# A change to a kernel

A Trainium2 kernel in raw Bass. Each change is traced through the code before it is run; then its result is given, and at the end why.

## The inputs

From the reference program:

~~~python
D_MODEL = 1024
BATCH = 1
SEQ = 512
DEPTH = 2
HEAD_DIM = 64
N_GROUPS = D_MODEL // HEAD_DIM
N_MEM_HEADS = 4
N_MIX_HEADS = N_GROUPS - N_MEM_HEADS
D_MIX = N_MIX_HEADS * HEAD_DIM
D_MEM = N_MEM_HEADS * HEAD_DIM
CHUNK = 128
Q_BLOCK = 128
N_MEM_TOKENS = 256
D_FF = 4 * D_MODEL
N_A_LAYERS = DEPTH - DEPTH // 2
N_B_LAYERS = DEPTH // 2
DN_ALPHA = (2 * DEPTH) ** 0.25
DN_BETA = (8 * DEPTH) ** -0.25
LN_EPS = 1e-5
kernel_name = "yoco_gmlp_fox_memory_hybrid"
_drawn_inputs = setup_inputs
def setup_inputs(seed: int = 0) -> dict:
    key = jax.random.key(seed)
    ks = jax.random.split(key, 20)
    f32 = jnp.float32
    d = D_MODEL
    nrm = lambda k, shp: jax.random.normal(k, shp, f32)
    x = nrm(ks[0], (BATCH, SEQ, d))
    mem = nrm(ks[1], (BATCH, N_MEM_TOKENS, d))
    a_w_in = nrm(ks[2], (N_A_LAYERS, d, 2 * D_MIX + D_MEM)) * d ** -0.5
    a_sgu_ln_g = 1.0 + 0.02 * nrm(ks[3], (N_A_LAYERS, D_MIX))
    a_sgu_ln_b = 0.02 * nrm(ks[4], (N_A_LAYERS, D_MIX))
    a_w_s = nrm(ks[5], (N_A_LAYERS, N_MIX_HEADS, CHUNK, CHUNK)) * (0.5 * CHUNK ** -0.5)
    a_b_s = 1.0 + 0.02 * nrm(ks[6], (N_A_LAYERS, N_MIX_HEADS, CHUNK))
    kv_wk = nrm(ks[7], (d, D_MIX)) * d ** -0.5
    kv_wv = nrm(ks[8], (d, D_MIX)) * d ** -0.5 * DN_BETA
    kv_wf = nrm(ks[9], (d, N_MIX_HEADS)) * d ** -0.5
    kv_w = jnp.concatenate([kv_wk, kv_wv, kv_wf], axis=-1)
    kv_b_f = jnp.linspace(1.0, 6.0, N_MIX_HEADS, dtype=f32) + 0.01 * nrm(ks[10], (N_MIX_HEADS,))
    b_w_q = nrm(ks[11], (N_B_LAYERS, d, D_MIX + D_MEM)) * d ** -0.5
    mk = nrm(ks[12], (DEPTH, d, D_MEM)) * d ** -0.5
    mv = nrm(ks[13], (DEPTH, d, D_MEM)) * d ** -0.5 * DN_BETA
    mem_w_kv = jnp.concatenate([mk, mv], axis=-1)
    w_o = nrm(ks[14], (DEPTH, D_MIX + D_MEM, d)) * (D_MIX + D_MEM) ** -0.5 * DN_BETA
    ln_g = 1.0 + 0.02 * nrm(ks[15], (DEPTH, 2, d))
    ln_b = 0.02 * nrm(ks[16], (DEPTH, 2, d))
    w_up = nrm(ks[17], (DEPTH, d, D_FF)) * d ** -0.5
    w_down = nrm(ks[18], (DEPTH, D_FF, d)) * D_FF ** -0.5 * DN_BETA
    return {"x": x, "mem": mem, "a_w_in": a_w_in, "a_sgu_ln_g": a_sgu_ln_g,
            "a_sgu_ln_b": a_sgu_ln_b, "a_w_s": a_w_s, "a_b_s": a_b_s,
            "kv_w": kv_w, "kv_b_f": kv_b_f, "b_w_q": b_w_q, "mem_w_kv": mem_w_kv,
            "w_o": w_o, "ln_g": ln_g, "ln_b": ln_b, "w_up": w_up, "w_down": w_down}
def setup_inputs(seed=0):
    import zlib
    import numpy as np
    out = dict(_drawn_inputs(seed))
    spreads = {}
    factors = {'mem': 4.469, 'a_sgu_ln_g': 28.711, 'a_sgu_ln_b': 29.714, 'a_b_s': 8.0, 'mem_w_kv': 3.627}
    for name, (base, spread) in spreads.items():
        noise = np.random.default_rng([zlib.crc32(name.encode()), seed]).standard_normal(out[name].shape)
        drawn = base * np.exp(spread * noise) if base else spread * noise
        out[name] = __import__('jax').numpy.asarray(drawn.astype(out[name].dtype))
    for name, factor in factors.items():
        out[name] = (out[name] * factor).astype(out[name].dtype)
    return out
~~~

## The kernel

This version passes the check below. Parts that the changes do not touch are left out, as marked.

~~~python
from contextlib import ExitStack
import concourse.bass as bass
from concourse import mybir
from concourse.alu_op_type import AluOpType as ALU
ACT = mybir.ActivationFunctionType
AX = mybir.AxisListType
F32 = mybir.dt.float32
F32R = mybir.dt.float32r
P = 128
HALF = P // 2
MASKED = -1.0e37
LN_EPS = 1e-5
class Pos:
    def __init__(self, base, trip=None, step=0):
        self.base, self.trip, self.step = base, trip, step
    def at(self, off=0, mul=1):
        n = self.base * mul + off
        return n if self.trip is None else self.trip * (self.step * mul) + n
    def half(self, off=0):
        n = (self.base + off) // 2
        return n if self.trip is None else self.trip * (self.step // 2) + n
    def plus(self, off):
        return Pos(self.base + off, self.trip, self.step)
    def times(self, mul, off=0):
        return Pos(self.base * mul + off, self.trip, self.step * mul)
    @property
    def slot(self):
        return self.base % 2
# ... lines 29 to 31 left out
def trunk_kernel(nc, x, mem, a_w_in, a_sgu_ln_g, a_sgu_ln_b, a_w_s, a_b_s, kv_w, kv_b_f, b_w_q,
                 mem_w_kv, w_o, ln_g, ln_b, norms, w_up, w_down, out):
    _, T, D = out.shape
    M = mem.shape[2]
    KT = D // P
    TT = T // P
    MT = M // P
    HEADS = a_w_s.shape[1]
    PAIRS = HEADS // 2
    DMIX = HEADS * HALF
    MEMPAIRS = (D - DMIX) // P
# ... lines 43 to 48 left out
    G_MEM = [[0, 1, 2, 3], [30, 31, 82, 83]]
# ... lines 50 to 58 left out
    B_FOX, G_FOX = 96, 86
# ... lines 60 to 69 left out
    STEP_A, STEP_B, STEP_FOX, STEP_LAST = 0, 2, 3, 8
    T_MV = 16
# ... lines 72 to 77 left out
    H_MV = 16
# ... lines 79 to 81 left out
    with ctx:
        def psum(name):
            return ctx.enter_context(nc.psum_tensor(name, [P, 512], F32))
        def sem(name):
            return ctx.enter_context(nc.semaphore(name))
        base = [(nc.sbuf_base + 63) // 64 * 64]
        def put(name, shape, dtype, offset=None):
            size = 4
            for n in shape[1:]:
                size *= n
            if offset is None:
                offset = base[0]
                base[0] += (size + 63) // 64 * 64
            assert offset + size <= nc.sbuf_usable_end, (name, offset + size)
            return nc.alloc_sbuf_tensor_at(name, shape, dtype, offset=offset)
        K1 = 1024
# ... lines 98 to 100 left out
        w_hi = put("w_hi", [P, 2, KT, P], F32R)
        w_lo = put("w_lo", [P, 2, KT, P], F32R)
        x32 = put("x32", [P, KT, T], F32)
        w_raw = put("w_raw", [P, 2, KT, P], F32)
# ... lines 105 to 112 stand in the diff
        causal = put("causal", [P, T], F32)
        head_rows = put("head_rows", [P, PAIRS], F32)
        eps_one = put("eps_one", [P, 2], F32)
# ... lines 116 to 120 left out
        sgu_stats = put("sgu_stats", [P, TT, PAIRS // 2, 6], F32)
# ... lines 122 to 131 left out
        mix_hi = put("mix_hi", [P, KT, T], F32R, top)
        mix_lo = put("mix_lo", [P, KT, T], F32R, top + 16 * K1)
        qm = put("qm", [P, 2 * MEMPAIRS, T], F32R, top + 32 * K1)
        A0 = top + 40 * K1
# ... lines 136 to 148 left out
        memt_hi = put("memt_hi", [P, KT, M], F32R, top)
        memt_lo = put("memt_lo", [P, KT, M], F32R, top + 8 * K1)
        mem_raw = put("mem_raw", [P, KT, M], F32, top + 16 * K1)
        open_hi = put("open_hi", [P, OPEN - 2, KT, P], F32R, A0)
        open_raw = put("open_raw", [P, OPEN - 2, KT, P], F32, A0 + 24 * K1)
        open_lo = put("open_lo", [P, OPEN - 2, KT, P], F32R, A0 + 40 * K1)
        ws_raw = put("ws_raw", [P, HEADS, P], F32, top + 22 * K1)
        qs = put("qs", [P, 2, 2, T], F32R, A0)
# ... lines 157 to 164 stand in the diff
        pm_hi = put("pm_hi", [P, 2, MT, T], F32R, B0)
        pm_lo = put("pm_lo", [P, 2, MT, T], F32R, B0 + 10 * K1)
        pn_hi = put("pn_hi", [P, 2, MT, T], F32R, top)
        pn_lo = put("pn_lo", [P, 2, MT, T], F32R, top + 16 * K1)
# ... lines 169 to 193 left out
        low = L0 + 12 * K1 + 512
# ... lines 195 to 216 left out
        proj = [psum("proj0"), psum("proj1")]
        sc = [psum("sc0"), psum("sc1")]
        tr = [psum("tr0"), psum("tr1")]
        pv = [psum("pv0"), psum("pv1")]
# ... lines 221 to 226 left out
        proj_free = [sem("proj_free0"), sem("proj_free1")]
# ... lines 228 to 238 left out
        mv_hi_ready, mk_copied = sem("mv_hi_ready"), sem("mk_copied")
# ... lines 240 to 252 left out
        pv_done, mix_hi_ready, mix_ready = sem("pv_done"), sem("mix_hi_ready"), sem("mix_ready")
        vt_done, vt_hi, vt_ready = sem("vt_done"), sem("vt_hi"), sem("vt_ready")
# ... lines 255 to 258 left out
        relu_sq, h_hi_ready, h_ready = sem("relu_sq"), sem("h_hi_ready"), sem("h_ready")
        shift_ready, shift_done, shifted = sem("shift_ready"), sem("shift_done"), sem("shifted")
        shift_out, pre_shifted = sem("shift_out"), sem("pre_shifted")
        sq_ready, sum_added, sq_added = sem("sq_ready"), sem("sum_added"), sem("sq_added")
# ... lines 263 to 268 stand in the diff
        row_done, y_centred = sem("row_done"), sem("y_centred")
        y_done, y_stored = sem("y_done"), sem("y_stored")
        out_landed = sem("out_landed")
        def down_parts(k):
# ... lines 273 to 328 left out
        def x32_tile(j):
            if j.trip is None:
                return x32[:, j.base, :]
            return x32[:, bass.ds(j.at(), 1), :].rearrange("p a t -> p (a t)")
# ... lines 333 to 338 stand in the diff
            return s.times(8, T_STEP[s.base >= STEP_B] + u)
        def hi_index(s, u):
            return s.times(8, H_STEP[s.base >= STEP_B] + u)
        def fox(s):
            return STEP_FOX <= s.base <= STEP_LAST
        def double(s):
            return s.trip is None and s.base == STEP_B
        def step_kind(s):
            return s.plus(-STEP_FOX) if fox(s) else s
        def ahead(s):
            return s.trip is None and s.base in (STEP_B, STEP_LAST)
        def step_tile(s):
            return step_kind(s).at() if fox(s) else PAIRS + step_kind(s).at()
        def keys(s, u):
            return u % TT + 1 if fox(s) else 2 * MT if double(s) else MT
        def values_bank(s):
            return sc[1] if s is not None and double(s) else pv[0]
        def own_rows(head):
            return slice(head * HALF, (head + 1) * HALF)
        def other_rows(head):
            return own_rows(1 - head)
# ... lines 360 to 378 left out
        def _(sp):
# ... lines 380 to 461 left out
            rows = out[0].rearrange("(t p) d -> p t d", p=P)
# ... lines 463 to 469 left out
        def _(pe):
            def products(target, terms, start=True, stop=True):
                for n, (lhs, rhs) in enumerate(terms):
                    last = pe.matmul(target, lhs, rhs, start=start and n == 0,
                                     stop=stop and n == len(terms) - 1)
                return last
# ... lines 476 to 478 left out
            def project(b, g, hi, lo, columns=T, order=range(KT), ready=None, parts=(0, KT),
                        start=True, stop=True, shifted=False):
                bank = up_bank(g)
# ... lines 482 to 495 left out
            def project_part(b, g, hi, lo, h, order=range(KT), parts=(0, KT), start=True, stop=True, shifted=False):
                own = tokens(h)
                for n in range(*parts):
                    k = order[n]
                    if n == 0:
                        pe.wait_ge(w_split, b.at(1))
                        if start:
                            wait(pe, proj_free[g.slot], g.half())
# ... lines 504 to 511 left out
            def turned(bank, pieces):
                at = 0
                for piece in pieces:
                    rows, n = piece.shape[0], piece.shape[-1]
# ... lines 516 to 518 left out
            def transposes(t, pieces):
                wait(pe, tr_free, t.at(-1))
                turned(tr[t.slot], pieces).then_inc(tr_done, 1)
            def first_projection():
                bank = proj[0][:, 0:M]
                for half in range(2):
                    tiles = range(half * KT // 2, (half + 1) * KT // 2)
# ... lines 526 to 544 left out
            def by_passes(b, g, bank, passes):
                wait(pe, proj_free[g.slot], g.half())
# ... lines 547 to 553 left out
            def opening_projection(b, g, hi, lo, hi_there=None, lo_there=None, columns=T):
                wh, wl = weights(b)
                tiles = range(KT)
# ... lines 557 to 560 left out
            def natural_values(m):
                b, g = B_MEM[0][2], Pos(G_MEM[0][2 + m])
                here = slice(m * P, (m + 1) * P)
                bank = proj[g.slot][:, 0:M].rearrange("p (c n) -> p c n", c=2)
                tiles = range(KT)
# ... lines 566 to 569 left out
            def memory_values():
                for c in range(2, 4):
                    g = Pos(G_MEM[1][c])
                    pe.wait_ge(proj_free[g.slot], g.half(2))
                transposes(Pos(T_MV), [v_tmp[:, c, m * P:(m + 1) * P] for m in range(MT) for c in range(2)])
            def scores(s, u):
# ... lines 576 to 578 left out
                bank = sc[u % 2]
                if fox(s):
                    c = step_kind(s).slot
                    if u == 0:
                        g = step_kind(s).times(3, G_FOX)
                        for q in (g, g.plus(1)):
                            pe.wait_ge(proj_free[q.slot], Pos(q.base, q.trip, q.step).half(2))
# ... lines 586 to 588 left out
                    if u == 1 and s.base == STEP_FOX:
                        pe.wait_ge(vt_ready, step_kind(s).at(1))
                    products(bank[:, 0:n], [(qc[:, c, head, here], kc[:, c, head, 0:n])], stop=False)
                    last = products(bank[:, 0:n], [(qs[:, c, head, here], ks[:, c, head, 0:n])], start=False)
                elif double(s):
                    if u == 0:
                        for q in range(MEMPAIRS):
                            pe.wait_ge(proj_free[q], (G_BQ + q) // 2 + 1)
# ... lines 597 to 599 left out
                else:
                    own = step_kind(s).at(head, 2)
                    if u == 0 and s.base == STEP_A:
                        for q in range(MEMPAIRS):
                            pe.wait_ge(proj_free[q], (G_AQ + q) // 2 + 1)
                    last = products(bank[:, 0:n], [(qm[:, own, here], mk_rest[:, own, :]), (qm[:, own, here], mk_twice[:, own, :])])
                last.then_inc(sc_done, 1)
            def turn(s, u):
# ... lines 608 to 624 stand in the diff
                g = Pos(G_AV + n)
                pe.wait_ge(proj_free[g.slot], g.half(2))
                wait(pe, z_out, (0, 0, 1, 2, 4, 3)[n])
                wait(pe, mix_ready, (0, 0, 1, 2, 2, 3)[n])
                for t in range(TT):
                    last = pe.transpose(pv[Z_BANK[n]][:, t * P:(t + 1) * P], v_tmp[:, g.slot, t * P:(t + 1) * P], ident[:, :])
                last.then_inc(z_turned, 1)
            def attend(s, head):
# ... lines 633 to 635 left out
                if s.trip is None and s.base < STEP_B:
                    pe.wait_ge(z_out, (1, 2, 3, 5)[2 * s.base + head])
                pe.wait_ge(tr_free, tr_index(s, head * TT + TT - 1).at(1))
                wait(pe, mix_ready, s.at(head - 1, 2))
                c = step_kind(s).slot
                if fox(s) and head == 0:
                    pe.wait_ge(vt_ready, step_kind(s).at(1))
# ... lines 643 to 654 stand in the diff
                pe.wait_ge(proj_free[g.slot], g.half(2))
                if double(s):
                    pe.wait_ge(exp_done, s.at(8, 8))
                else:
                    pe.wait_ge(mix_ready, s.at(1, 2))
                for t in range(TT):
                    last = pe.transpose(values_bank(s)[:, t * P:(t + 1) * P], v_tmp[:, g.slot, t * P:(t + 1) * P], ident[:, :])
# ... lines 662 to 695 left out
            def project_two(b, g, n, between=None):
                blocks = (b, g), (b.plus(1), g.plus(1))
                def high(c, k, h):
                    (u, q), own = blocks[c], tokens(h)
                    wh, wl = weights(u)
                    if k == 0 and h == 0:
                        pe.wait_ge(w_split, u.at(1))
                        if up_bank(q) is proj[q.slot]:
                            wait(pe, proj_free[q.slot], q.half())
                    pe.wait_ge(x_hi_ready, KT * (2 * n + 1 + h) + k + 1)
                    products(up_bank(q)[:, own], [(wh[:, k], x_hi[:, k, own]), (wl[:, k], x_hi[:, k, own])], k == 0, False)
                def low(c, k, h):
# ... lines 708 to 735 left out
            def out_start(layer, c, n):
                def ready(n):
                    if layer:
                        pe.wait_ge(mix_ready, 2 * STEP_B + n + 1 if n < 2 else 2 * (STEP_FOX + n - 2) + 2)
                    elif n < 2:
                        pe.wait_ge(mix_ready, 2 * n + 2)
# ... lines 742 to 764 left out
            def shift_sum(n):
                pe.wait_ge(shift_ready, n + 1)
                products(sc[0][:, :], [(ones_r[:, :], shift_in[:, :])]).then_inc(shift_done, 1)
# ... lines 768 to 890 left out
            def spatial_gate():
# ... lines 892 to 894 left out
                for j in range(PAIRS):
                    both = slice(2 * j, 2 * j + 2)
# ... lines 897 to 921 left out
            def cumulate():
# ... lines 923 to 925 left out
                pe.wait_ge(exp_done, 8 * STEP_B + 7)
# ... lines 927 to 947 left out
            pe.wait_ge(mk_copied, 2 * MEMPAIRS)
# ... lines 949 to 990 left out
        def _(act):
            def prepare(b):
# ... lines 993 to 996 left out
                act.copy(weights(b)[0], raw(b)).then_inc(w_hi_ready, 1)
            def prepare_row(k):
# ... lines 999 to 1004 left out
                act.copy(down_parts(k)[0], w_raw[:, b.slot].rearrange("p k n -> p (k n)")).then_inc(w_hi_ready, 1)
            def turned_hi(t, target, source=None):
                act.wait_ge(tr_done, t.at(1))
                act.copy(target, tr[t.slot][:, :] if source is None else source).then_inc(tr_hi, 1)
# ... lines 1009 to 1016 left out
            def plain(b, g, target, function=ACT.Copy):
                act.wait_ge(w_used, b.at(1))
                act.activation(target, up_bank(g)[:, 0:target.shape[-1]], function).then_inc(proj_free[g.slot], 1)
            def memory_hi(n):
                pair = slice(2 * n, 2 * n + 2)
                act.wait_ge(mem_landed[n // 2], 16)
                act.copy(memt_hi[:, pair], mem_raw[:, pair]).then_inc(mem_hi_ready, 1)
            def memory_projection(layer, c):
                b, g = Pos(B_MEM[layer][c]), Pos(G_MEM[layer][c])
                if c < 2:
                    halves(b, g, [mk_twice[own_rows(head), 2 * c + head, :] for head in range(2)],
                           [mk_twice[other_rows(head), 2 * c + head, :] for head in range(2)] if layer else None)
                else:
# ... lines 1030 to 1038 stand in the diff
                n = keys(s, u) * P
                if ahead(s) and u >= 2:
                    act.wait_ge(tr_done, tr_index(s, u - 2).at(1))
                act.wait_ge(max_done, s.at(u + 1, 8))
                if double(s):
                    for head in range(2):
                        own, column = slice(head * M, (head + 1) * M), slice(2 * u + head, 2 * u + head + 1)
# ... lines 1046 to 1049 left out
                act.activation(probs[:, u % 2, 0:n], sc[u % 2][:, 0:n], ACT.Exp, bias=neg_max[:, u:u + 1],
                               scale=-1.0 if fox(s) else 1.0, accum_out=row_sum[:, u:u + 1]).then_inc(exp_done, 1)
            def turned_probs(s, u):
                n, t = keys(s, u), tr_index(s, u)
                turned_hi(t, turned_places(s, u)[0],
                          tr[t.slot][:, 0:n * P].rearrange("p (j t) -> p j t", j=n))
            def attended(s, head):
                rows = slice(head * HALF, (head + 1) * HALF)
                act.wait_ge(pv_done, s.at(head + 1, 2))
                if double(s):
                    for part in range(2):
                        last = act.copy(mix_hi[own_rows(part), PAIRS + head, :], pv[part][own_rows(part), :])
                    last.then_inc(mix_hi_ready, 1)
# ... lines 1063 to 1068 stand in the diff
                plain(b, g, v_tmp[:, g.slot, :])
            def cum_rows(pair):
                act.wait_ge(f_step, 6)
                for head in range(2):
                    rows = other_rows(head)
                    last = act.activation(kc[rows, pair.slot, head, :], cum[rows, :].bitcast(F32), ACT.Copy,
                                          scale=head_rows[rows, pair.base:pair.base + 1])
                last.then_inc(row_ready, 1)
            def fox_head(b, g, c, head):
                j, rows = (g.base - G_FOX) // 3 % 2, own_rows(head)
# ... lines 1079 to 1081 left out
            def pair_step(s, b=None, g=None, values=None, early=None, lead=None):
# ... lines 1083 to 1115 left out
                if double(s):
                    act.wait_ge(cum_done, 1)
                    act.copy(cum[:, :], sc[0][:, :]).then_inc(f_act, 1)
# ... lines 1119 to 1122 left out
                if b is not None:
                    step_projection(s, b.plus(2), g.plus(2), 2)
                if early is not None:
                    cum_rows(values)
# ... lines 1127 to 1133 stand in the diff
                else:
                    act.wait_ge(proj_free[g.slot], g.half(2))
                    wait(act, sq_added, j.at(ADD0[n] - 1))
                act.activation(square[:, j.slot, :], x32_tile(j), ACT.Square).then_inc(sq_ready, 1)
            def part_squares(n, j, h):
                g, own = part_g(n, h, j), tokens(h)
                act.wait_ge(proj_free[g.slot], g.half(2))
                act.wait_ge(sq_added, added(n, j - 2, h if j - 2 >= WHOLE[n] else None))
                act.activation(square[:, j % 2, own], x32[:, j, own], ACT.Square).then_inc(sq_ready, 1)
            def shift_source(n, g):
                act.wait_ge(proj_free[g % 2], g // 2 + 1)
                act.copy(shift_in[:, :], x32[:, 0]).then_inc(shift_ready, 1)
# ... lines 1146 to 1149 left out
            def finish(n, h, tiles):
                own, m = tokens(h), 2 * n + h
                for k in tiles:
                    if shared(h, k):
                        act.wait_ge(fin_shared, shared_at(n, k))
                        act.copy(x_hi[:, k, own], x32[:, k, own]).then_inc(x_hi_ready, 1)
# ... lines 1156 to 1162 left out
                    else:
                        act.activation(x32[:, k, own], x32[:, k, own], ACT.Identity, **gain).then_inc(fin_ready, 1)
                        act.wait_ge(fin_ready, fin_at(n, h, k))
                        act.copy(x_hi[:, k, own], x32[:, k, own]).then_inc(x_hi_ready, 1)
            def feed_forward(layer):
                for half in range(2):
                    def up(tile):
# ... lines 1170 to 1175 left out
                        act.wait_ge(proj_free[g.slot], g.half(2))
# ... lines 1177 to 1280 left out
            act.wait_ge(z_out, PAIRS)
            for n in range(TT):
                act.activation(z_nat[:, n], z_nat[:, n], ACT.Gelu_apprx_tanh).then_inc(z_gelu, 1)
            for c in range(PAIRS):
# ... lines 1285 to 1287 left out
                if c == 0:
# ... lines 1289 to 1291 left out
                    act.copy(bs_rows[:, :, :], bs_raw[:, :, :]).then_inc(bs_hi, 1)
                elif c in (2, 3):
                    act.wait_ge(zg_ready, TT)
                    for j in range(3 * (c - 2), 3 * (c - 1)):
                        act.copy(z_hi[:, j], z_nat[:, :, j * P:(j + 1) * P]).then_inc(z_hi_ready, 1)
                if c in (1, 3, 4):
# ... lines 1298 to 1300 left out
                    act.copy(ws_hi[:, four], ws_raw[:, four]).then_inc(ws_hi_ready, 1)
            for j in range(PAIRS + 1):
                if j == 2:
                    prepare(Pos(B_WO[0] + 1))
                for c in range(2):
                    if j:
                        act.wait_ge(sgu_gated, 2 * (j - 1) + c + 1)
                        act.copy(mix_hi[:, j - 1, c * 2 * P:(c + 1) * 2 * P], gated(j - 1, c)).then_inc(sgu_hi, 1)
            prepare(Pos(LEAD_UNITS[0]))
            act.wait_ge(sgu_ready, 2 * PAIRS)
# ... lines 1311 to 1330 left out
            act.copy(tri_r[:, :], tri_f[:, :]).then_inc(tri_set, 1)
# ... lines 1332 to 1355 left out
        def _(dve):
            def rest(target, whole, hi):
                return dve.tensor_tensor(target, whole, hi.bitcast(F32), ALU.subtract)
            def prepare(b):
# ... lines 1360 to 1363 left out
                rest(lo, raw(b), hi).then_inc(w_split, 1)
            def prepare_row(k):
# ... lines 1366 to 1368 left out
                rest(lo, w_raw[:, b.slot].rearrange("p k n -> p (k n)"), hi).then_inc(w_split, 1)
            def turned_lo(t, h, target, hi, source=None):
                dve.wait_ge(tr_hi, h.at(1))
                rest(target, tr[t.slot][:, :] if source is None else source, hi).then_inc(tr_free, 1)
            def halves(g, q, targets, his, scale=1.0):
# ... lines 1374 to 1381 left out
                last.then_inc(proj_free[g.slot], 1)
            def memory_lo(n):
                pair = slice(2 * n, 2 * n + 2)
                dve.wait_ge(mem_hi_ready, n + 1)
                rest(memt_lo[:, pair], mem_raw[:, pair], memt_hi[:, pair]).then_inc(mem_split, 1)
            def memory_keys(layer, c):
                halves(Pos(G_MEM[layer][c]), Pos(Q_MEM[layer] + c),
                       [mk_rest[own_rows(head), 2 * c + head, :] for head in range(2)],
                       [mk_twice[own_rows(head), 2 * c + head, :] for head in range(2)])
            def memory_queries(g, q, c):
                halves(g, q, [qm[other_rows(head), 2 * c + head, :] for head in range(2)],
                       [qm[own_rows(head), 2 * c + head, :] for head in range(2)], SCALE)
# ... lines 1394 to 1403 stand in the diff
                    dve.tensor_reduce(neg_max[:, 2 * u:2 * u + 2], sc[u % 2][:, :].rearrange("p (h m) -> p h m", h=2), AX.X, ALU.max,
                                      negate=True).then_inc(max_done, 1)
                    return
                n = keys(s, u) * P
                if fox(s):
                    own = sc[u % 2][:, 0:n]
                    dve.tensor_tensor_reduce(own, own, causal[:, T - n:T], -1.0, -MASKED, ALU.add, ALU.min,
# ... lines 1411 to 1428 left out
            def turned_probs(s, u):
                n, t = keys(s, u), tr_index(s, u)
                hi, lo = turned_places(s, u)
                turned_lo(t, hi_index(s, u), lo, hi,
                          tr[t.slot][:, 0:n * P].rearrange("p (j t) -> p j t", j=n))
            def attended(s, head):
                rows = slice(head * HALF, (head + 1) * HALF)
                dve.wait_ge(mix_hi_ready, s.at(head + 1, 2))
                if double(s):
                    for part in range(2):
                        last = rest(mix_lo[own_rows(part), PAIRS + head, :], pv[part][own_rows(part), :], mix_hi[own_rows(part), PAIRS + head, :])
# ... lines 1440 to 1447 stand in the diff
            def gate_stats(n):
                dve.wait_ge(z_gelu, n + 1)
                for part in range(PAIRS // 2):
                    dve.bn_stats(sgu_stats[:, n, part], z_nat[:, n, part * 2 * P:(part + 1) * 2 * P]).then_inc(bn_counted, 1)
                dve.wait_ge(bn_counted, (n + 1) * (PAIRS // 2))
# ... lines 1453 to 1462 left out
            def gate_norm(n):
                dve.wait_ge(bn_step, TT + 1)
                dve.wait_ge(zn_ready, n + 1)
                dve.scalar_tensor_tensor(out=z_nat[:, n], in0=z_nat[:, n], scalar=sgu_rstd[:, n:n + 1], in1=b_all[:, :],
                                         op0=ALU.mult, op1=ALU.add).then_inc(zg_ready, 1)
            def fox_query(pair, g, head):
                j, rows = pair.slot, own_rows(head)
                dve.wait_ge(fox_q_hi, pair.at(head + 1, 2))
                last = dve.scalar_tensor_tensor(out=qs[other_rows(head), j, head, :], in0=proj[g.slot][rows, :], scalar=SCALE,
                                                in1=qs[rows, j, head, :].bitcast(F32), op0=ALU.mult, op1=ALU.subtract)
                if head:
                    last.then_inc(proj_free[g.slot], 1)
            def fox_key(pair, g, head):
                j, rows = pair.slot, own_rows(head)
                dve.wait_ge(fox_k_hi, pair.at(head + 1, 2))
                last = rest(kc[rows, j, head, :], proj[g.slot][rows, :], ks[rows, j, head, :])
                if head:
                    last.then_inc(proj_free[g.slot], 1)
            def cum_rows(pair):
                dve.wait_ge(f_step, 6)
                for head in range(2):
                    rows = other_rows(head)
# ... lines 1485 to 1487 left out
            def pair_step(s, b=None, g=None, values=None, early=None, lead=None):
# ... lines 1489 to 1492 left out
                for u in range(8):
# ... lines 1494 to 1501 left out
                    if double(s) and u == 0:
                        dve.wait_ge(f_step, 3)
                        dve.wait_ge(f_act, 2)
                        dve.tensor_tensor(f_sp[:, :, :], f_ln[:, :, :], f_neg[:, :, :], ALU.add).then_inc(f_step, 1)
# ... lines 1506 to 1536 left out
                if double(s):
                    dve.wait_ge(f_act, 4)
                    for r in (32, 96):
                        last = rest(cum[r:r + 32, :], sc[0][r:r + 32, :], cum[r:r + 32, :])
                    last.then_inc(f_step, 1)
                if early is not None:
                    prepare(early)
                elif s.base >= STEP_B and values is not None:
                    cum_rows(values)
# ... lines 1546 to 1553 stand in the diff
                dve.scalar_tensor_tensor(out=tile if target is None else target, in0=tile, scalar=ALPHA if first else 1.0, in1=up_bank(g)[:, :],
                                         op0=ALU.mult, op1=ALU.add).then_inc(proj_free[g.slot], 1)
            def shift_tiles(n, g):
                for j in range(2):
                    dve.wait_ge(proj_free[j], g // 2 + 1)
                    dve.tensor_tensor(x32[:, j], x32[:, j], shift[:, :], ALU.subtract).then_inc(shifted, 1)
            def shifted_residual(n, b, g, j):
# ... lines 1561 to 1564 left out
                dve.tensor_tensor(tile, tile, proj[g.slot][:, :], ALU.add).then_inc(proj_free[g.slot], 1)
            def pre_shift(j):
                dve.tensor_tensor(x32[:, j], x32[:, j], shift[:, :], ALU.subtract).then_inc(pre_shifted, 1)
            def part_residual(n, b, j, h):
# ... lines 1569 to 1575 left out
                if n % 2:
                    dve.tensor_tensor(x32[:, j, own], x32[:, j, own], proj[g.slot][:, 0:HT], ALU.add).then_inc(proj_free[g.slot], 1)
                else:
                    dve.scalar_tensor_tensor(out=x32[:, j, own], in0=x32[:, j, own], scalar=ALPHA, in1=proj[g.slot][:, 0:HT],
                                             op0=ALU.mult, op1=ALU.add).then_inc(proj_free[g.slot], 1)
# ... lines 1581 to 1584 left out
            def add_last(n):
                own, g = tokens(0), part_g(n, 0, KT - 1)
                dve.wait_ge(proj_free[g.slot], g.half(2))
                for source, adds, sums in ((x32[:, KT - 1, own], sum_added, total), (square[:, 1, own], sq_added, total_sq)):
# ... lines 1589 to 1591 left out
                    dve.tensor_tensor(sums[:, own], sums[:, own], source, ALU.add).then_inc(adds, 1)
# ... lines 1593 to 1608 left out
            def finish(n, h, between={}):
# ... lines 1610 to 1614 left out
                def affine(k):
                    dve.wait_ge(par_landed, 16)
                    dve.wait_ge(fin_moved, KT * m + k + 1)
                    dve.tensor_scalar(x32[:, k, own], x32[:, k, own], par[:, KT * n + k:KT * n + k + 1],
                                      par[:, 32 + KT * n + k:33 + KT * n + k], ALU.mult, ALU.add).then_inc(fin_shared, 1)
# ... lines 1620 to 1634 left out
            def trunk_tail(n):
                own = tokens(1)
                for k in TAIL:
                    dve.wait_ge(x_hi_ready, KT * (2 * n + 2) + k + 1)
                    rest(x_lo[:, k, own], x32[:, k, own], x_hi[:, k, own]).then_inc(x_tail, 1)
            def feed_forward(layer):
                for half in range(2):
                    def up(tile):
# ... lines 1643 to 1646 left out
                        dve.wait_ge(proj_free[g.slot], g.half(2))
# ... lines 1648 to 1652 left out
                        rest(h_lo[:, here, :], raw, h_hi[:, here, :]).then_inc(h_ready, 1)
# ... lines 1654 to 1789 left out
            for j in range(PAIRS + 1):
                if j == 2:
                    prepare(Pos(B_WO[0] + 1))
                for c in range(2):
# ... lines 1794 to 1798 left out
                    for head in range(2):
                        rows = slice(head * HALF, (head + 1) * HALF)
# ... lines 1801 to 1844 left out
            for t in range(TT):
# ... lines 1846 to 1858 left out
                for c, part in enumerate(halves_of):
                    dve.wait_ge(y_centred, 2 * t + c + 1)
                    dve.scalar_tensor_tensor(out=y_nat[:, t, part], in0=y_nat[:, t, part], scalar=y_rstd[:, t:t + 1],
                                             in1=b_out[:, part], op0=ALU.mult, op1=ALU.add).then_inc(y_done, 1)
        @block.gpsimd
        def _(pool):
            steps = [0]
            def behind(instruction):
                steps[0] += 1
                instruction.then_inc(pool_step, 1)
                pool.wait_ge(pool_step, steps[0])
# ... lines 1870 to 1885 left out
            for head in range(2):
                pool.wait_ge(const_ready, 2 + head)
                pool.memset(mk_rest[other_rows(head), head:2 * MEMPAIRS:2, :].bitcast(F32), 0.0).then_inc(const_ready, 1)
            for c in range(MEMPAIRS):
                pool.wait_ge(qk_hi, Q_MEM[0] + c + 1)
                for head in range(2):
                    own = 2 * c + head
                    pool.tensor_copy(mk_twice[other_rows(head), own, :], mk_twice[own_rows(head), own, :]).then_inc(mk_copied, 1)
# ... lines 1894 to 1914 left out
            def tile_there(n, j, g):
                if j.base < 2 and j.trip is None:
                    pool.wait_ge(shifted, 2 * n + j.base + 1)
                else:
                    pool.wait_ge(proj_free[g.slot], g.half(2))
            def add_tile(n, j, g):
                first = j.base == 1
                tile_there(n, j, g)
                for source, adds, sums, other in ((x32_tile(j), sum_added, total, x32[:, 0]),
# ... lines 1924 to 1928 left out
                    pool.tensor_tensor(sums[:, :], other if first else sums[:, :], source, ALU.add).then_inc(adds, 1)
            def add_part(n, j, h):
                g, own = part_g(n, h, j), tokens(h)
                pool.wait_ge(proj_free[g.slot], g.half(2))
                for source, adds, sums in ((x32[:, j, own], sum_added, total), (square[:, j % 2, own], sq_added, total_sq)):
# ... lines 1934 to 1936 left out
                    pool.tensor_tensor(sums[:, own], sums[:, own], source, ALU.add).then_inc(adds, 1)
            def layer_norm(n):
# ... lines 1939 to 1953 left out
                if n == 1:
# ... lines 1955 to 1961 left out
                    for head in range(2):
                        pool.memset(qc[other_rows(head), :, head, :].bitcast(F32), 1.0).then_inc(lf_ones, 1)
                        pool.wait_ge(lf_ones, head + 1)
            def copy_heads(pair):
                c = pair % 2
                for head in range(2):
                    rows = own_rows(head)
                    pool.wait_ge(fox_q_hi, 2 * pair + head + 1)
                    pool.tensor_copy(qc[rows, c, head, :], qs[rows, c, head, :]).then_inc(q_copied, 1)
                    pool.wait_ge(q_copied, 2 * pair + head + 1)
                for head in range(2):
                    pool.wait_ge(fox_k_hi, 2 * pair + head + 1)
                    pool.tensor_copy(ks[other_rows(head), c, head, :], ks[own_rows(head), c, head, :]).then_inc(k_copied, 1)
# ... lines 1975 to 1982 stand in the diff
def kernel(**inputs):
    import numpy as np
    import concourse.bacc as bacc
# ... lines 1986 to 2006 left out
~~~

## The check

Each version is built for the chip and then run in the instruction-level simulator with its race detector on. The run must end, and the outputs must be finite and agree with the reference within bounds. A version can fail by a data race, a semaphore race, a deadlock, NaN or inf, wrong values, a read of memory that it has not written, or a refusal by the build. The simulator fills memory that was never written with NaN and refuses most reads of bytes that still belong to an earlier tile.

## Change 1, to the kernel above

~~~diff
--- before.py
+++ after.py
@@ -105,8 +105,7 @@
         MK = base[0]
         mk_twice = put("mk_twice", [P, 2 * MEMPAIRS, M], F32R)
         mk_rest = put("mk_rest", [P, 2 * MEMPAIRS, M], F32R)
-        mv_hi = put("mv_hi", [P, MT, MEMPAIRS * P], F32R)
-        mv_lo = put("mv_lo", [P, MT, MEMPAIRS * P], F32R)
+        mv_cat = put("mv_cat", [P, MT, MEMPAIRS, 4 * HALF], F32R)
         ident = put("ident", [P, P], F32)
         ones_r = put("ones_r", [P, P], F32R)
         minus_r = put("minus_r", [P, P], F32R)
@@ -157,8 +156,8 @@
         qc = put("qc", [P, 2, 2, T], F32R, A0 + 8 * K1)
         ks = put("ks", [P, 2, 2, T], F32R, A0 + 16 * K1)
         kc = put("kc", [P, 2, 2, T], F32R, A0 + 24 * K1)
-        v_hi = put("v_hi", [P, 2, TT, P], F32R, A0 + 32 * K1)
-        v_lo = put("v_lo", [P, 2, TT, P], F32R, A0 + 36 * K1)
+        v_cat = put("v_cat", [P, 2, TT, 4 * HALF], F32R, A0 + 32 * K1)
+        small = put("small", [P, T], F32, A0 + 66 * K1)
         B0 = A0 + 40 * K1
         pb_hi = [put("pb_hi0", [P, TT + 1, T], F32R, B0), put("pb_hi1", [P, TT, TT + 1, P], F32R, B0)]
         pb_lo = [put("pb_lo0", [P, TT + 1, T], F32R, B0 + 10 * K1), put("pb_lo1", [P, TT, TT + 1, P], F32R, B0 + 10 * K1)]
@@ -263,6 +262,7 @@
         stat_done, spread_done = sem("stat_done"), sem("spread_done")
         ln_step, ln_root = sem("ln_step"), sem("ln_root")
         bn_root = sem("bn_root")
+        small_ready, lo_made = sem("small_ready"), sem("lo_made")
         z_turned, z_out, z_gelu = sem("z_turned"), sem("z_out"), sem("z_gelu")
         fin_scaled, fin_moved, fin_ready, fin_shared = sem("fin_scaled"), sem("fin_moved"), sem("fin_ready"), sem("fin_shared")
         y_counted, y_step, y_rooted = sem("y_counted"), sem("y_step"), sem("y_rooted")
@@ -333,6 +333,21 @@
         def up_bank(g):
             spare = [G_UP[layer][0] + c for layer in range(2) for c in (1, 2)] + [G_WO[layer] + 2 for layer in range(2)]
             return tr[g.slot] if g.trip is None and g.base in spare else proj[g.slot]
+        def quarters(cat):
+            return cat.rearrange("p n (q d) -> p n q d", q=4)
+        def value_hi(cat):
+            return quarters(cat)[:, :, 0:4:3, :]
+        def value_lo(cat):
+            return quarters(cat)[:, :, 1:3, :]
+        def by_heads(bank):
+            return bank.rearrange("p (n h d) -> p n h d", h=2, d=HALF)
+        def mem_cat():
+            return mv_cat[:, :, :, :].rearrange("p m c x -> p (m c) x")
+        def stacked(s):
+            return not double(s) and s.base != STEP_LAST
+        def stacked_at(s, head):
+            steps = s.base if s.base < STEP_B else s.base - 1
+            return 2 * steps + head + 1
         def gated(j, c):
             return v_tmp[:, c, 0:2 * P] if j % 2 else gate_even[:, c]
         def tr_index(s, u):
@@ -608,17 +623,18 @@
                 pe.wait_ge(probs_ready, s.at(u + 1, 8))
                 tiles = [probs[:, u % 2, j * P:(j + 1) * P] for j in range(keys(s, u))]
                 transposes(tr_index(s, u), tiles[::-1] if fox(s) and u >= TT else tiles)
+            def value_terms(cat, head, ph, pl, two):
+                both, low = cat[:, head * P:(head + 1) * P], cat[:, HALF:3 * HALF]
+                return [(both, ph), (both, pl)] + ([] if two else [(low, ph)])
             def attend_pair(s, pair):
                 pe.wait_ge(tr_free, tr_index(s, pair * TT + TT - 1).at(1))
                 wait(pe, mix_ready, s.at(pair - 1, 2))
                 ph, pl = double_places(pair)
-                own = slice(pair * P, (pair + 1) * P)
                 for head in range(2):
                     if pair == 0 and head == 1:
                         pe.wait_ge(f_step, 1)
                     for j in range(MT):
-                        vh, vl = mv_hi[:, j, own], mv_lo[:, j, own]
-                        last = products(pv[head][:, :], [(vh, ph[:, head, j, :]), (vh, pl[:, head, j, :]), (vl, ph[:, head, j, :])],
+                        last = products(pv[head][:, :], value_terms(mv_cat[:, j, pair], head, ph[:, head, j, :], pl[:, head, j, :], False),
                                         j == 0, j == MT - 1)
                 last.then_inc(pv_done, 1)
             def turn_z(n):
@@ -643,12 +659,9 @@
                 tiles = TT if fox(s) else MT
                 for j in range(tiles):
                     seen = slice(j * P if fox(s) else 0, T)
-                    if fox(s):
-                        vh, vl = v_hi[:, c, j], v_lo[:, c, j]
-                    else:
-                        vh, vl = mv_hi[:, j, c * P:(c + 1) * P], mv_lo[:, j, c * P:(c + 1) * P]
                     ph, pl = seen_places(s, head, j)
-                    last = products(pv[head][:, seen], [(vh, ph), (vh, pl), (vl, ph)], j == 0, j == tiles - 1)
+                    last = products(pv[head][:, seen], value_terms(v_cat[:, c, j] if fox(s) else mv_cat[:, j, c], head, ph, pl, stacked(s)),
+                                    j == 0, j == tiles - 1)
                 last.then_inc(pv_done, 1)
             def turn_values(s, j):
                 g = j.times(3, G_FOX + 2)
@@ -1030,9 +1043,9 @@
                     plain(b, g, v_tmp[:, c - 2, 0:M])
             def natural_values(m):
                 act.wait_ge(w_used, B_MEM[0][2 + m] + 1)
-                act.copy(mv_hi[:, m], proj[G_MEM[0][2 + m] % 2][:, 0:M]).then_inc(mv_hi_ready, 1)
+                act.copy(value_hi(mv_cat[:, m]), by_heads(proj[G_MEM[0][2 + m] % 2][:, 0:M])).then_inc(mv_hi_ready, 1)
             def memory_values():
-                turned_hi(Pos(T_MV), mv_hi[:, :, :], tr[T_MV % 2][:, :].rearrange("p (m c) -> p m c", m=MT))
+                turned_hi(Pos(T_MV), value_hi(mem_cat()), by_heads(tr[T_MV % 2][:, :]))
             def memory_queries(b, g, c):
                 halves(b, g, [qm[own_rows(head), 2 * c + head, :] for head in range(2)], scale=SCALE)
             def exponentials(s, u):
@@ -1063,6 +1076,8 @@
                     return
                 act.copy(mix_hi[rows, bass.ds(step_tile(s), 1), :], pv[head][rows, :].rearrange("p (a t) -> p a t", a=1))\
                     .then_inc(mix_hi_ready, 1)
+                if stacked(s):
+                    act.copy(small[rows, :], pv[head][other_rows(head), :]).then_inc(small_ready, 1)
             def step_projection(s, b, g, c):
                 if s.base < STEP_B:
                     wait(act, z_turned, g.base - G_AV - 1)
@@ -1127,7 +1142,7 @@
                 attended(s, 1)
                 if values is not None:
                     act.wait_ge(vt_done, values.at(1))
-                    act.copy(v_hi[:, values.slot], values_bank(s)[:, :].rearrange("p (t c) -> p t c", t=TT)).then_inc(vt_hi, 1)
+                    act.copy(value_hi(v_cat[:, values.slot]), by_heads(values_bank(s)[:, :])).then_inc(vt_hi, 1)
             def squares(n, j, g):
                 if j.base < 2:
                     act.wait_ge(shifted, 2 * n + j.base + 1)
@@ -1394,10 +1409,9 @@
             def natural_values(m):
                 g = G_MEM[0][2 + m]
                 dve.wait_ge(mv_hi_ready, m + 1)
-                rest(mv_lo[:, m], proj[g % 2][:, 0:M], mv_hi[:, m]).then_inc(proj_free[g % 2], 1)
+                rest(value_lo(mv_cat[:, m]), by_heads(proj[g % 2][:, 0:M]), value_hi(mv_cat[:, m])).then_inc(proj_free[g % 2], 1)
             def memory_values():
-                turned_lo(Pos(T_MV), Pos(H_MV), mv_lo[:, :, :], mv_hi[:, :, :],
-                          tr[T_MV % 2][:, :].rearrange("p (m c) -> p m c", m=MT))
+                turned_lo(Pos(T_MV), Pos(H_MV), value_lo(mem_cat()), value_hi(mem_cat()), by_heads(tr[T_MV % 2][:, :]))
             def row_max(s, u):
                 dve.wait_ge(sc_done, s.at(u + 1, 8))
                 if double(s):
@@ -1440,8 +1454,19 @@
                     last.then_inc(mix_ready, 1)
                     return
                 tile = bass.ds(step_tile(s), 1)
-                rest(mix_lo[rows, tile, :], pv[head][rows, :].rearrange("p (a t) -> p a t", a=1),
-                     mix_hi[rows, tile, :]).then_inc(mix_ready, 1)
+                last = rest(mix_lo[rows, tile, :], pv[head][rows, :].rearrange("p (a t) -> p a t", a=1), mix_hi[rows, tile, :])
+                if stacked(s):
+                    n = stacked_at(s, head)
+                    last.then_inc(lo_made, 1)
+                    if fox(s):
+                        return
+                    dve.wait_ge(lo_made, n)
+                    dve.wait_ge(small_ready, n)
+                    last = dve.tensor_tensor(mix_lo[rows, tile, :], mix_lo[rows, tile, :].bitcast(F32),
+                                             small[rows, :].rearrange("p (a t) -> p a t", a=1), ALU.add)
+                elif fox(s) and head == 0:
+                    dve.wait_ge(mix_ready, 2 * STEP_LAST)
+                last.then_inc(mix_ready, 1)
             def natural_z(n):
                 dve.wait_ge(z_turned, n + 1)
                 dve.tensor_copy(z_nat[:, :, n * P:(n + 1) * P], pv[Z_BANK[n]][:, :].rearrange("p (t c) -> p t c", t=TT)).then_inc(z_out, 1)
@@ -1546,8 +1571,8 @@
                 attended(s, 1)
                 if values is not None:
                     dve.wait_ge(vt_hi, values.at(1))
-                    rest(v_lo[:, values.slot], values_bank(s)[:, :].rearrange("p (t c) -> p t c", t=TT),
-                         v_hi[:, values.slot]).then_inc(vt_ready, 1)
+                    rest(value_lo(v_cat[:, values.slot]), by_heads(values_bank(s)[:, :]),
+                         value_hi(v_cat[:, values.slot])).then_inc(vt_ready, 1)
             def residual(n, b, g, j, first=True, target=None):
                 tile = x32_tile(j)
                 dve.wait_ge(w_used, b.at(1))
@@ -1975,8 +2000,17 @@
                     pool.wait_ge(k_copied, 2 * pair + head + 1)
             for n in range(2):
                 layer_norm(n)
-            for pair in range(PAIRS):
+            def add_small(s, head):
+                rows, n = slice(head * HALF, (head + 1) * HALF), stacked_at(s, head)
+                own = mix_lo[rows, step_tile(s), :]
+                pool.wait_ge(small_ready, n)
+                pool.wait_ge(lo_made, n)
+                pool.tensor_tensor(own, own.bitcast(F32), small[rows, :], ALU.add).then_inc(mix_ready, 1)
+            copy_heads(0)
+            for pair in range(1, PAIRS):
                 copy_heads(pair)
+                for head in range(2):
+                    add_small(Pos(STEP_FOX + pair - 1), head)
             layer_norm(2)
 _INS = ["x", "mem", "a_w_in", "a_sgu_ln_g", "a_sgu_ln_b", "a_w_s", "a_b_s", "kv_w", "kv_b_f", "b_w_q",
         "mem_w_kv", "w_o", "ln_g", "ln_b", "norms", "w_up", "w_down"]
~~~

### Trace

1. Hunks in order.
   - SBUF: `mv_hi`/`mv_lo` become `mv_cat` [P,2,2,256]. `v_hi`/`v_lo` become `v_cat` [P,2,4,256] at A0+32K. `small` [P,512] is new at A0+66K.
   - Semaphores `small_ready` and `lo_made` are new.
   - Helpers: `quarters`, `value_hi`, `value_lo`, `by_heads`, `mem_cat`, `stacked`, `stacked_at`.
   - PE: `value_terms` is new; `attend_pair` and `attend` use it, writing pv[0] and pv[1].
   - Act: the high value parts go to the cat buffers, and there is an added copy pv → `small`.
   - DVE: the low parts go to the cat buffers. `attended` increments `lo_made`, then adds `small` itself on the memory steps. Step 8 head 0 waits on `mix_ready`.
   - Pool: `add_small` follows `copy_heads(pair)` for pairs 1..5.

2. Space. The two old mv buffers took 2·256·4·2 = 4096 bytes, and `mv_cat` takes 2·2·256·4 = 4096. The old v pair took 8192, and `v_cat` takes 2·4·256·4 = 8192, ending at A0+40K = B0. Later bases stay where they were. `small` covers A0+66K to A0+68K. pb_lo0 ends at B0+20K = A0+60K, and pm_lo ends at A0+58K. `open_lo` starts at A0+40K; `open_raw`, which has the same shape, starts 16K before it, so it is at most 16K long and ends by A0+56K. None of these reach `small`. The buffers in lines 136 to 148 and 169 to 193 are left out, so overlap with those cannot be decided.

3. Does the packing match the matmul? Quarters 0 and 3 hold hi0 and hi1; quarters 1 and 2 hold lo0 and lo1. `cat[:, head*P:(head+1)*P]` is [hi0, lo0] for head 0 and [lo1, hi1] for head 1. Head 0 thus gets its high product in rows 0-63 and its low product in rows 64-127. Head 1 gets high in 64-127 and low in 0-63. Both agree with `own_rows` and `other_rows`. For unstacked steps `cat[:, HALF:3*HALF]` is [lo0, lo1], so own rows gain lo·ph; the other rows hold junk that nobody reads.

4. Source views. `by_heads(proj[:, 0:M])` is 2×2×64, matching `value_hi(mv_cat[:, m])`. `memory_values` transposes with m outer and c inner, and `mem_cat` merges (m c) in that order: 4×2×64 = 512. `v_cat[:, slot]` gives 4×2×64 against the 512-column bank. Each operand has a partition dimension and three free ones, with partitions in dim 0. In the double step, `mv_cat[:, j, pair]` is pair's value, and attended takes `pv[part][own_rows(part)]`. Shapes agree.

5. Are the values equal? Before, the terms were vh·ph, vh·pl, vl·ph. Stacked now gives own rows vh·(ph+pl) and other rows vl·(ph+pl), one extra tiny term. `mix_hi` takes own rows, `mix_lo` takes the remainder and then adds `small`. The sum is preserved within rounding. All pv rows are written: the first j has `seen` from 0 with start set.

6. Counts of the new semaphores. Stacked steps are 0, 1, 3, 4, 5, 6, 7. `stacked_at` gives 1,2; 3,4; then step 3 gives 5,6; step 7 gives 13,14. Step 2 is double and returns before the increment, and step 8 is not stacked. Act increments `small_ready` once per stacked head; DVE increments `lo_made` likewise. The base-only arithmetic needs unrolled steps; `fox(s)` and `head_rows[rows, pair.base:...]` likewise use only base. The step calls themselves are left out.

7. Does `small` get overwritten early? Act writes index n = 2s+head after `pv_done`. PE's `attend` for n waits `mix_ready ≥ n-1`, so index n-2, the previous user of those rows, has completed. That `mix_ready` now comes from the add that reads `small`. Step 3 head 0 waits for 5, which includes step 1's adds. Closed by `wait(pe, mix_ready, s.at(head - 1, 2))`.

8. Does PE reuse pv too early? `turn_values` waits `mix_ready ≥ 2s+1`. For fox that increment follows both `small_ready` and `lo_made`, so Act's second read and DVE's read are over. On memory steps DVE waits on `small_ready` before the increment. The bank is free on every route.

9. PSUM conflict: after `mix_hi_ready`, DVE reads pv[head][rows] while Act may read pv[head][other_rows]. The same bank is involved. The Trainium skill's PSUM page says collisions are per bank × 32-partition quadrant, and reads in different quadrants ran clean. Rows 0-63 and 64-127 share no quadrant. The old `fox_query` overlaps with Act's other head in one proj bank in the same manner. No collision.

10. Order of `mix_ready` increments across engines. DVE supplies 1 to 6. Pool supplies 7 to 16, the first gated by DVE's `lo_made` 5, later in DVE's strict FIFO than its sixth `mix_ready`. DVE supplies 17 only after `dve.wait_ge(mix_ready, 2 * STEP_LAST)`, which is 16. The handovers are ordered.

11. Order within Pool. `add_small(s,0)` and `add_small(s,1)` have no wait on Pool's own completion between them, and PE waits for the intermediate 2s+1. Could head 1's increment come first? The ops use partitions 0-63 and 64-127, hence different Q7 cores. The Trainium skill's GPSIMD page says cores may start the next instruction early, but completion needs all eight, idle ones included, while the PSUM page calls the GpSimdE queue strict FIFO. `copy_heads` does wait after each copy of its own, which hints at caution, but its data may need that. Head 1 also waits for `lo_made` and `small_ready` of head 1, which come a whole attend later. Neither of those is a formal order against head 0's completion. This remains a modest semaphore-race risk.

12. Deadlock at Pool: `copy_heads(p)` precedes the adds of step s = p+2. It needs `fox_q_hi` and `fox_k_hi` of pair p, made from projections g and g+1 ahead of the value projection. PE's attend(s, 0) and (s, 1) need only `mix_ready` 2s-1 and 2s, from step s-1. `turn_values` needs 2s+1 but concerns g+2, after Q and K. For p=5, `add_small` serves step 7, giving 16; step 8 then proceeds. The exact PE order is in left-out lines; no printed cycle appears.

13. Legality and RAW. Pool touches only SBUF, writing [64,512]. The DVE add has both inputs from the same start partition. Its read of the just-written `mix_lo` is covered by `dve.wait_ge(lo_made, n)`. Act copies 64 partitions across halves, as `fox_query` does on DVE and the layer 1 key `halves` do on Act.

14. Value buffers. The first `both` product reads low parts at once. For fox, `vt_ready` precedes head 0, and Act writes a slot only after `vt_done` of a later PE transpose. `mv_cat` for layer 1 is likewise written after `tr_done` for T_MV; the PE place of that transpose is left out.

15. Weighing: no certain fault was found. The riskiest access is Act's write of `small`, closed by the `mix_ready` wait of step 7. Residual risks are Pool's two unserialised increments and the left-out layout near A0+66K. The forecast is a pass.

Verdict before the run: it passes the check (chance of passing: 73 in 100).

### Result

The version failed with a semaphore race.

~~~text
SemaphoreRace: DVE (I-8711) increments semaphore 170:mix_ready from 16 to 17 and is not ordered after PE (I-4121)'s wait for it >= 16, which can be met by Pool (I-9500) (incremented it to 16) and also by this update: on hardware the wait may pass after either.
~~~

## Trying a fix

The message says that DVE's 17 on `mix_ready` may come before PE's wait for 16 is met by Pool's increment. PE has such a wait in `attend`, `s.at(head - 1, 2)` at step 8, head 1. For step 8, head 0, the change issues `last = rest(mix_lo...)` first, then `dve.wait_ge(mix_ready, 2 * STEP_LAST)`, and `last.then_inc(mix_ready, 1)` attaches the increment to the `rest` in front of the wait. Pool's sixteenth increment therefore orders nothing before it; `pv_done` of head 0 precedes PE's head 1 wait. The late `elif` wait is the fault. The repair can put the wait for 16 ahead of the instruction that carries 17. On memory steps `last` is the add issued behind its waits, so the slip is not repeated.

~~~diff
--- before.py
+++ after.py
@@ -1455,4 +1455,6 @@
                     return
                 tile = bass.ds(step_tile(s), 1)
+                if s.base == STEP_LAST and head == 0:
+                    dve.wait_ge(mix_ready, 2 * STEP_LAST)
                 last = rest(mix_lo[rows, tile, :], pv[head][rows, :].rearrange("p (a t) -> p a t", a=1), mix_hi[rows, tile, :])
                 if stacked(s):
@@ -1465,6 +1467,4 @@
                     last = dve.tensor_tensor(mix_lo[rows, tile, :], mix_lo[rows, tile, :].bitcast(F32),
                                              small[rows, :].rearrange("p (a t) -> p a t", a=1), ALU.add)
-                elif fox(s) and head == 0:
-                    dve.wait_ge(mix_ready, 2 * STEP_LAST)
                 last.then_inc(mix_ready, 1)
             def natural_z(n):
~~~

DVE's 17 now comes behind its own wait for 16, hence after the Pool increment that PE's wait counts, which is enough for a wait for at least a count. No count changes. Pool's sixteenth increment needs only `small_ready` and `lo_made` 14, both from step 7, so no cycle appears. What remains is Pool's two adds without a wait between them, and a later user of the bytes of `small` in left-out lines. A pass is likely. Chance of passing: 84 in 100.

The patched version passed the check.

The run confirms the order of wait and increment, though not on a chip, and the patch cures the fault. It delays DVE's head 0 `rest` at step 8 until Pool's last add. "Pool's sixteenth increment" is Pool's tenth, and it does not need "only" `small_ready` and `lo_made` 14: `copy_heads(5)` stands before it in Pool's queue. PE's wait is likely `out_start`'s, which asks for the same count ahead of `attend` of head 1.

## Why change 1 failed

The rule is the message's: another engine's update that is ordered neither after a wait nor after the increments it counted can meet that wait. Before the change DVE made every printed increment of `mix_ready`, in its own queue order.

Chip harm is unclear. pv[1] would be free through the Act and DVE queue order, but `out_start` could pass before Pool's last add to `mix_lo` (not run).

The trace in hindsight. Step 10 went wrong: "DVE supplies 17 only after `dve.wait_ge(mix_ready, 2 * STEP_LAST)`". It took the order of the source lines `wait_ge`, `then_inc` for the order of events, and asked only whether increments follow each other, not whether 17 is ordered with a PE wait for 16.

The handover from 6 to 7 differs. Pool's 7 stands behind its wait for `lo_made` 5, which DVE raises after its sixth `mix_ready`, so 7 is ordered after the increments that a wait for 6 counts. PE's `vt_ready` 1, waited for before `attend` of step 3, also comes after the sixth. At step 8 nothing put DVE's 17 behind Pool's last increment, and `vt_ready` 6 says nothing of it.

Step 11 is false in saying different Q7 cores: counted from the start partition, rows 0-63 and rows 64-127 both use the first four. Pool's two adds, which it suspected, still have no wait on Pool's own completion between them in the patched version, which passed.

To carry over. When increments of one semaphore move between engines, find the instruction that each `then_inc` is attached to, and check that it is issued behind the guarding wait. Then check the waits near the handover for a second engine's increment that is ordered neither after the wait nor after the increments it counts.
